# A change to a kernel

A Trainium2 kernel in Tile. Each change is traced through the code before it is run; then its result is given, and at the end why.

## The inputs

From the reference program:

~~~python
D_MODEL = 1024
BATCH = 1
SEQ = 256
DEPTH = 2
CTX_LEN = 256
GRID_W = 64
EPS = 1e-6
MLSTM_HEADS = 4
MLSTM_HEAD_DIM = D_MODEL // 8
MLSTM_WIDTH = MLSTM_HEADS * MLSTM_HEAD_DIM
MLSTM_CHUNK = 128
FORGET_BIAS = 4.0
SGU_GROUPS = 4
SGU_WIDTH = D_MODEL // 4
SGU_CHUNK = 128
CONV_WIDTH = D_MODEL // 4
CONV_K = 31
MIX_WIDTH = MLSTM_WIDTH + SGU_WIDTH + CONV_WIDTH
FFN_HIDDEN = int(math.ceil(8 * D_MODEL / 3 / 256)) * 256
Q_OFF = 0
K_OFF = MLSTM_WIDTH
V_OFF = 2 * MLSTM_WIDTH
O_OFF = 3 * MLSTM_WIDTH
GATE_OFF = 4 * MLSTM_WIDTH
SGU_OFF = GATE_OFF + 4 * MLSTM_HEADS
CONV_OFF = SGU_OFF + 2 * SGU_WIDTH
IN_COLS = CONV_OFF + 2 * CONV_WIDTH
HEAD_DIM = 64
N_HEADS = D_MODEL // HEAD_DIM
HEADS_A = N_HEADS // 2
HEADS_B = N_HEADS - HEADS_A
GQA_GROUP = 4
KV_A = HEADS_A // GQA_GROUP
KV_B = HEADS_B // GQA_GROUP
WINDOW = 128
Q_BLOCK = 128
HEADS_C = D_MODEL // (2 * HEAD_DIM)
FFN_HIDDEN_2 = ((8 * D_MODEL // 3 + 255) // 256) * 256
ROPE_THETA = 10000.0
NEG_INF = -1e30
def setup_inputs(seed=0):
    out = dict(first_inputs(seed))
    for name, value in second_inputs(seed + 1).items():
        if name != "x":
            out[name + "_2"] = value
    return out
def setup_inputs(seed=0):
    import zlib
    import numpy as np
    out = dict(_drawn_inputs(seed))
    spreads = {}
    factors = {'norm1_g': 5.265,
     'mlstm_g': 8.0,
     'sgu_ln_g': 8.0,
     'sgu_ln_b': 8.0,
     'sgu_b': 8.0,
     'conv_b': 8.0,
     'conv_ln_g': 8.0,
     'conv_ln_b': 8.0,
     'norm2_g': 6.511,
     'final_g': 2.76,
     'norm_mix_w_2': 8.0,
     'norm_ffn_w_2': 6.717,
     'ev_qn_a_2': 8.0,
     'ev_kn_a_2': 8.0,
     'ev_qn_b_2': 8.0,
     'ev_kn_b_2': 8.0,
     'ev_sink_a_2': 8.0,
     'od_qn_2': 8.0,
     'od_kn_2': 8.0,
     'od_lq1_2': 64.0,
     'od_lk1_2': 64.0,
     'od_lq2_2': 4.819,
     'od_lk2_2': 53.261,
     'od_subln_2': 64.0}
    for name, (base, spread) in spreads.items():
        noise = np.random.default_rng([zlib.crc32(name.encode()), seed]).standard_normal(out[name].shape)
        drawn = base * np.exp(spread * noise) if base else spread * noise
        out[name] = __import__('jax').numpy.asarray(drawn.astype(out[name].dtype))
    for name, factor in factors.items():
        out[name] = (out[name] * factor).astype(out[name].dtype)
    return out
~~~

## The kernel

This version passes the check below. Parts that the changes do not touch are left out, as marked.

~~~python
import math
from contextlib import ExitStack
import numpy as np
import concourse.bass as bass
import concourse.tile as tile
from concourse import mybir
F32 = mybir.dt.float32
F32R = mybir.dt.float32r
I32 = mybir.dt.int32
AF = mybir.ActivationFunctionType
ALU = mybir.AluOpType
AX = mybir.AxisListType
PSUM = bass.MemoryType.PSUM
D = 1024
KT = 8
T = 512
EPS = 1e-6
HID = 2816
HT = 22
HALF = 11
NEG = -1e30
CTX = (0, 256)
LAT = (256, 512)
ALL = (0, 512)
PV = {}
# ... lines 26 to 30 left out
NPV = _off
RV = {"bv": (0, 512), "bs": (512, 256), "slg": (768, 256), "slb": (1024, 256)}
NRV = 1280
# ... lines 34 to 36 left out
CS = {"ident": (0, 128), "mf": (128, 128), "mb": (256, 128)}
NCS = 384
CG = {"sel": (0, 512), "reset": (512, 512)}
NCG = 1024
GN = {(0, 0, 1): 0, (0, 1, 1): 1, (0, 0, 2): 2, (0, 1, 2): 3, "final": 4,
      (1, 0, 1): 5, (1, 1, 1): 6, (1, 0, 2): 7, (1, 1, 2): 8}
IN1 = ["gates", "k0", "k1", "k2", "k3", "q0", "q1", "q2", "q3", "V0", "V1", "a0", "g0", "a1", "g1", "u0", "u1", "S0",
       "o0", "o1", "o2", "o3"]
LOW = 300
LOWC = 600
HSB = 3
LOWN = 300
SMM = 0
STOP = 2
TAIL = 2
HEAD = 2
PTACT = True
MANUAL = False
LATE = 4
RATE = {"ev": 0.6, "evo": 1.5, "od": 1.8}
RS = 2
START = (5, 6)
PE_C = [1, 3, 4]
PACE = {"m1": 1.5, "o": 0.5, "f00": 5.0, "d00": 4.0, "f01": 1.5, "d01": 1.0, "f10": 1.0, "d10": 1.0}
DO = lambda names: [("do", t) for t in names.split()]
PLAN = [DO("a0 g0") + [("low", LOWC, "conv", 0)] + DO("a1 g1") + [("low", LOWC, "conv", 1)] + DO("S0") + [("low", LOWN, "sgu_norm")]
        + DO("k2 k3 q0 q1 q2 q3 V0 V1") + [("low", LOW, "mods")]
        + [("step", 0, 0, True, True, True)] + DO("u0") + [("step", 1, 1, True, True, True)] + DO("u1")
        + [("low", LOWN, "sgu_mix", 0), ("low", LOWN, "sgu_mix", 1), ("low", LOWN, "conv_norm"), ("step", 1, 0, False, True, True)]
        + DO("o0") + [("step", 0, 1, False, True, True)] + DO("o1") + [("step", 2, 0, False, True, True)]
        + DO("o2 o3") + [("post", 1), ("post", 0), ("step", 3, 1, False, True, True), ("split",)]
        + [("step", 3, 0, False, False, True), ("step", 2, 1, False, False, True), ("post", 3), ("post", 2), ("out",)],
        DO("k2 k3 q0 q1 q2 q3 V0 V1") + [("step", 0, 0, True, True, False)] + DO("a0") + [("step", 1, 1, True, True, False)] + DO("g0")
        + [("step", 1, 0, False, True, False)] + DO("a1") + [("step", 0, 1, False, True, False)] + DO("g1") + [("conv", 0)] + DO("o0 o1")
        + [("step", 2, 0, False, True, True)] + DO("o2 o3") + [("conv", 1), ("step", 3, 1, False, True, True)] + DO("u0 u1")
        + [("step", 3, 0, False, False, True)] + DO("S0") + [("step", 2, 1, False, False, True), ("conv_norm",), ("sgu_norm",),
        ("sgu_mix", 0), ("sgu_mix", 1), ("post", 3), ("post", 2)]]
EV = ["k", "v", "qa0", "qa1", "qb0", "qb1"]
OD = ["k0", "q0", "k1", "q1", "k2", "q2", "k3", "q3", "v0", "v1", "v2", "v3"]
class Net:
    def __init__(self, ctx, tc, i, o, dbg=None):
        self.tc, self.nc, self.i, self.o, self.dbg = tc, tc.nc, i, o, dbg or {}
        nc = self.nc
        self.glob = ctx.enter_context(tc.tile_pool(name="glob", bufs=1))
        self.wp = ctx.enter_context(tc.tile_pool(name="wp", bufs=3))
        self.mp = ctx.enter_context(tc.tile_pool(name="mp", bufs=2))
        self.np_ = ctx.enter_context(tc.tile_pool(name="np", bufs=2))
        self.ps = ctx.enter_context(tc.tile_pool(name="ps", bufs=3, space=PSUM))
# ... lines 85 to 90 left out
        self.cols = g.tile([128, 4 * KT], F32, name="cols")
        nc.sync.dma_start(out=self.cols, in_=i["ccol"])
        nc.scalar.activation(out=self.cols, in_=self.cols, func=AF.Silu)
        self.cst = g.tile([128, NCS], F32, name="cst")
        nc.sync.dma_start(out=self.cst, in_=i["cst"])
        self.ident = self.C("ident")
        self.gn = g.tile([128, 9, KT], F32, name="gn")
        nc.sync.dma_start(out=self.gn, in_=i["gn"])
        self.mb_t = g.tile([128, 4, 48], F32, name="modb")
        nc.sync.dma_start(out=self.mb_t, in_=i["modb"])
        self.cv = [None, None]
        self.xT = [g.tile([128, T], F32, name=f"xT{k}") for k in range(KT)]
        self.ones = g.tile([128, 128], F32, name="ones")
        nc.vector.memset(self.ones, 1.0)
        self.aH = [g.tile([128, T], F32R, name=f"aH{k}") for k in range(KT)]
        self.aL = [g.tile([128, T], F32R, name=f"aL{k}") for k in range(KT)]
    def C(self, name):
        o, w = CS[name]
        return self.cst[:, o:o + w]
    def cvec(self, b, s):
        nc = self.nc
        t = self.cv[s] = self.mp.tile([128, D], F32, tag="cv", name=f"cv{b}{s}")
        nc.sync.dma_start(out=t, in_=self.i["cvec"][2 * b + s:2 * b + s + 1, :].to_broadcast([128, D]))
        nc.scalar.activation(out=t, in_=t, func=AF.Silu)
    def cvecs(self, b):
        for s in range(2):
            self.cvec(b, s)
    def mod_new(self, b, l):
        self.mod[b, l] = self.glob.tile([128, 2, 48], F32, name=f"mod{b}{l}")
        for w in (1, 2):
            self.modA[b, l, w] = self.glob.tile([128, 2, KT], F32, name=f"modA{b}{l}{w}")
    def mod_gain(self, b, l, c, s):
        wh = 1 if c == 1 else 2
        self.nc.vector.scalar_tensor_tensor(out=self.modA[b, l, wh][:, s, :], in0=self.mvec(b, l, c, s), scalar=1.0,
                                            in1=self.gn[:, GN[b, l, wh], :], op0=ALU.add, op1=ALU.mult)
    def mod_tile(self, b, l, j, streams, w=None):
        nc = self.nc
        m = self.mod[b, l]
        if w is None:
            w = self.mp.tile([128, D], F32, tag="mw", bufs=2, name=f"mw{b}{l}{j}")
        nc.sync.dma_start(out=w, in_=self.i["modw"][b, l, j])
        for s in streams:
            junk = self.mp.tile([128, D], mybir.dt.bfloat16, tag="junk", bufs=1, name="junk")
# ... lines 134 to 139 left out
    def mods_pe(self, c, room, pr, pm, between=None):
        nc = self.nc
        for k in range(KT):
            if between is not None:
                between(k)
            w = room()
            nc.sync.dma_start(out=w, in_=self.i["modn"][PE_C.index(c), k])
            for h in range(2):
                nc.tensor.matmul(out=pr[32 * h:32 * h + 2, :], lhsT=self.cols[:, 2 * k:2 * k + 2], rhs=w[:, 512 * h:512 * h + 512],
                                 start=k == 0, stop=k == KT - 1)
        row = room()
        for h in range(2):
            nc.scalar.copy(out=row[0:2, 512 * h:512 * h + 512], in_=pr[32 * h:32 * h + 2, :])
        for j in range(KT):
            nc.tensor.transpose(out=pm[:, 2 * j:2 * j + 2], in_=row[0:2, 128 * j:128 * j + 128], identity=self.ident[0:2, 0:2])
        m = self.mod[0, 0][:, :, 8 * c:8 * c + 8]
        nc.vector.tensor_tensor(out=m, in0=pm[:, 0:16].rearrange("p (j s) -> p s j", s=2),
                                in1=self.mb_t[:, 0, 8 * c:8 * c + 8].unsqueeze(1).to_broadcast([128, 2, KT]), op=ALU.add)
        if c in (1, 4):
            wh = 1 if c == 1 else 2
            gn = self.gn[:, GN[0, 0, wh], :].unsqueeze(1).to_broadcast([128, 2, KT])
            nc.vector.scalar_tensor_tensor(out=self.modA[0, 0, wh], in0=m, scalar=1.0, in1=gn, op0=ALU.add, op1=ALU.mult)
    def start(self):
        nc = self.nc
        with ExitStack() as ctx:
            mf = ctx.enter_context(self.tc.tile_pool(name="mf", bufs=4))
            pp = ctx.enter_context(self.tc.tile_pool(name="nps", bufs=1, space=PSUM))
            pc, pb, pr, pm = [pp.tile([128, T], F32, name=n) for n in ("npc", "npb", "pr", "pm")]
            self.cvec(0, 1)
            self.cvec(0, 0)
            acc = None
            for k in range(KT):
                nc.sync.dma_start(out=self.xT[k], in_=self.i["xT"][:, k, :])
                sq = mf.tile([128, T], F32, tag="sq", name="sq")
                nc.scalar.activation(out=sq, in_=self.xT[k], func=AF.Square)
                if acc is None:
                    acc = sq
                elif k < KT - 1:
                    a2 = mf.tile([128, T], F32, tag="sqa", name="sqa")
                    nc.vector.tensor_tensor(out=a2, in0=acc, in1=sq, op=ALU.add)
                    acc = a2
            def between(k):
                if k == RS:
                    self.rstd_rows([acc, sq], T, 1.0 / D, pc, pb)
                self.mod_tile(0, 0, k, (1, 0), mf.tile([128, D], F32, tag="mw", name=f"mw00{k}"))
                if k in START:
                    self.pre.append(self.weights(self.i["win1"][0][len(self.pre)]))
            self.mods_pe(1, lambda: mf.tile([128, D], F32, tag="mn", name="mn"), pr, pm, between)
            for s, cols in ((1, CTX), (0, LAT)):
                for k in range(KT):
                    self.apply(self.xT, k, cols, self.modA[0, 0, 1][:, s, k:k + 1], self.mod[0, 0][:, s, k:k + 1], pb[:, cols[0]:cols[1]])
    def mod_queue(self, b, l, tiles, streams):
        for j in tiles:
            self.bg.append((len(streams), lambda j=j: self.mod_tile(b, l, j, streams), (b, l, j // 8)))
    def work(self, n):
        self.credit = min(self.credit + n, 2.0 * n + 4.0)
        while self.bg and self.credit >= self.bg[0][0]:
            c, fn, _ = self.bg.pop(0)
            self.credit -= c
            if self.fence is None or c == 0:
                fn()
            else:
                with self.tc.issue_after(self.fence):
                    fn()
    def need(self, key):
        while any(x[2] == key for x in self.bg):
            self.credit = self.bg[0][0]
            self.work(0.0)
    def mvec(self, b, l, c, s):
        return self.mod[b, l][:, s, 8 * c:8 * c + 8]
    def rsq(self, x, n, scale, alone=False):
        nc = self.nc
        t_ = lambda nm: self.np_.tile([128, 8], F32, tag=nm, name=nm)[:, :n]
# ... lines 213 to 215 left out
        if alone and self.long is not None:
            self.tc.add_manual_dep(r.ins, self.long.name, mybir.DependencyInfo(mybir.DependencyClass.NoSync, mybir.DependencyReason.DATA),
# ... lines 218 to 225 left out
    def rstd_rows(self, sqs, n, scale, pc, pb):
        nc = self.nc
        nt = n // 128
        for t in range(nt):
            for i, sq in enumerate(sqs):
                nc.tensor.matmul(out=pc[:, t:t + 1], lhsT=sq[:, 128 * t:128 * t + 128], rhs=self.ones[:, 0:1],
                                 start=i == 0, stop=i == len(sqs) - 1)
        y = self.rsq(pc[:, :nt], nt, scale, True)
        dg = self.np_.tile([128, T], F32, tag="dg", bufs=1, name="dg")
        for t in range(nt):
            nc.vector.tensor_scalar(out=dg[:, 128 * t:128 * t + 128], in0=self.ident, scalar1=y[:, t:t + 1], scalar2=None, op0=ALU.mult)
        nc.tensor.matmul(out=pb[:, :n], lhsT=self.ones, rhs=dg[:, :n], start=True, stop=True)
    def rstd(self, src, cols, pc, pb):
# ... lines 239 to 242 left out
        for k in range(KT):
            sq = self.np_.tile([128, 256], F32, tag="sq", bufs=3, name="sq")
# ... lines 245 to 249 left out
            else:
                a2 = self.np_.tile([128, 256], F32, tag="sqa", name="sqa")
# ... lines 252 to 254 left out
    def norm(self, src, cols, A, B, room=None):
        nc = self.nc
        c0, c1 = cols
        n = c1 - c0
        with ExitStack() as ctx:
            if room is None:
                pp = ctx.enter_context(self.tc.tile_pool(name="nps", bufs=1, space=PSUM))
                room = lambda nm: pp.tile([128, T], F32, name=nm)
            pc, pb = room("npc"), room("npb")
            self.rstd(src, cols, pc, pb)
            for k in range(KT):
                self.apply(src, k, cols, A[:, k:k + 1], B[:, k:k + 1], pb[:, :n])
    def apply(self, src, k, cols, a, b, pb):
        nc = self.nc
        c0, c1 = cols
        t = self.np_.tile([128, 256], F32, tag="xn", name="xn")[:, :c1 - c0]
        hi, lo = self.aH[k][:, c0:c1], self.aL[k][:, c0:c1]
        nc.vector.scalar_tensor_tensor(out=t, in0=src[k][:, c0:c1], scalar=a, in1=pb, op0=ALU.mult, op1=ALU.mult)
        nc.scalar.activation(out=hi, in_=t, func=AF.Identity, bias=b, scale=1.0)
        self.fence = nc.vector.scalar_tensor_tensor(out=lo, in0=t, scalar=b, in1=hi, op0=ALU.add, op1=ALU.subtract).ins
    def split_plain(self, x, hi, lo):
        self.nc.scalar.copy(out=hi, in_=x)
        self.fence = self.nc.vector.tensor_tensor(out=lo, in0=x, in1=hi, op=ALU.subtract).ins
    def weights(self, src, n=1024):
        nc = self.nc
        pool, tg = self.wsrc[self.wcount % len(self.wsrc)]
        self.wcount += 1
        kw = {} if not tg else {"bufs": 1}
        raw = pool.tile([128, 1024], F32, tag="raw" + tg, name="raw", **kw)
        nc.sync.dma_start(out=raw[:, :n], in_=src)
        hi = pool.tile([128, 1024], F32R, tag="hi" + tg, name="whi", **kw)
        nc.scalar.copy(out=hi[:, :n], in_=raw[:, :n])
        lo = pool.tile([128, 1024], F32R, tag="lo" + tg, name="wlo", **kw)
        nc.vector.tensor_tensor(out=lo[:, :n], in0=raw[:, :n], in1=hi[:, :n], op=ALU.subtract)
        return hi, lo
    def more_weights(self, pool, n):
        self.wsrc = [(self.wp, "")] * 3 + [(pool, f"x{j}") for j in range(n)]
        self.wcount = 0
    def less_weights(self):
        self.wsrc = [(self.wp, "")]
    def mm3(self, out, wh, wl, xh, xl, start, stop):
        mm = self.nc.tensor.matmul
        mm(out=out, lhsT=wh, rhs=xh, start=start, stop=False)
        mm(out=out, lhsT=wh, rhs=xl, start=False, stop=False)
        mm(out=out, lhsT=wl, rhs=xh, start=False, stop=stop)
    def accA(self, outs, ws, xs, cols, first=True, last=True):
        c0, c1 = cols
        H, L = xs
        n = len(H)
        for k in range(n):
            q = slice(128 * k, 128 * k + 128)
            for out, w in zip(outs, ws):
                self.mm3(out, w[0][:, q], w[1][:, q], H[k][:, c0:c1], L[k][:, c0:c1], first and k == 0, last and k == n - 1)
    def accB(self, out, ws, t):
        for k in range(KT):
            w, q = ws[k // 4], slice(256 * (k % 4), 256 * (k % 4) + 256)
            xh, xl = self.aH[k][:, 128 * t:128 * t + 128], self.aL[k][:, 128 * t:128 * t + 128]
            self.mm3(out, xh, xl, w[0][:, q], w[1][:, q], k == 0, k == KT - 1)
    def mm_tile(self, name="mm"):
        return self.ps.tile([128, T], F32, tag="mm", name=name)
    @staticmethod
    def order(n, colsets, head, tail):
        if len(colsets) == 1:
            return [(j, colsets[0]) for j in range(n)]
        out = [(j, c) for c in colsets for j in range(head)]
        out += [(j, ALL) for j in range(head, n - tail)]
        out += [(j, c) for c in colsets for j in range(n - tail, n)]
        return out
    def residual(self, j, ps, cols, gains):
        nc = self.nc
        c0, c1 = cols
        for s, (a, b) in ((1, CTX), (0, LAT)):
            a, b = max(a, c0), min(b, c1)
            if a < b:
                r = nc.vector.scalar_tensor_tensor(out=self.xT[j][:, a:b], in0=ps[:, a - c0:b - c0],
                                                   scalar=gains[s][:, j:j + 1], in1=self.xT[j][:, a:b],
                                                   op0=ALU.mult, op1=ALU.add)
                self.fence = r.ins
    def out_proj(self, src, colsets, gains, pace, after=None):
        ws = {}
        gains = self.gains(gains)
        for j, cols in self.order(KT, colsets, 0, TAIL):
            if j not in ws:
                ws[j] = self.weights(src[j])
            n = cols[1] - cols[0]
            p = self.mm_tile("po")
            self.accA([p[:, :n]], [ws[j]], (self.aH, self.aL), cols)
            self.residual(j, p, cols, gains)
            if after is not None and j == KT - 1 and cols == CTX:
                after()
            self.work(pace)
    def ffn(self, gu, dn, colsets, gains, phase, after=None):
# ... lines 347 to 349 left out
        with self.tc.tile_pool(name="ffn", bufs=1) as fp:
# ... lines 351 to 354 left out
            for hf in range(2):
                tg = "" if both else str(hf) + "_"
                hH = [fp.tile([128, w_h], F32R, tag=f"hH{tg}{i}", name=f"hH{i}") for i in range(HALF)]
                hL = [fp.tile([128, w_h], F32R, tag=f"hL{tg}{i}", name=f"hL{i}") for i in range(HALF)]
                hs.append((hH, hL))
                ws = {}
                for i, cols in self.order(HALF, colsets, HEAD if hf == 0 else 0, 0):
# ... lines 362 to 372 left out
                    sg = fp.tile([128, T], F32, tag="sg", bufs=2, name="sg")
                    nc.scalar.activation(out=sg[:, :n], in_=pg[:, :n], func=AF.Silu)
                    h = fp.tile([128, T], F32, tag="hf", bufs=2, name="hf")
# ... lines 376 to 385 left out
    def down(self, dns, colsets, gains, hs, pace, skew, after=None):
# ... lines 387 to 390 left out
        for j, cols in (self.order(KT, colsets, 0, TAIL if skew else 0) if both else [(j, LAT) for j in range(KT)]):
            c0, c1 = cols if both else (0, 256)
            p = self.mm_tile("pd")
            for n, (q, a, b) in enumerate(todo):
                if (j, n) not in ws:
                    ws[j, n] = self.weights(dns[q][j][:, 128 * a:128 * b], 128 * (b - a))
                H, L = hs[q]
# ... lines 398 to 403 left out
    def mixer1(self, l, pace):
        nc, tc = self.nc, self.tc
        last = l == 1
        with ExitStack() as ctx:
            mx = ctx.enter_context(tc.tile_pool(name="mx", bufs=1))
            pp = ctx.enter_context(tc.tile_pool(name="pp", bufs=1, space=PSUM))
            pv = mx.tile([128, NPV], F32, name="pv")
            nc.sync.dma_start(out=pv, in_=self.i["pv1"][l])
            sel = mx.tile([128, 512], F32, name="sel")
            nc.sync.dma_start(out=sel, in_=self.i["cstg"][:, 0:512])
            rv = mx.tile([128, NRV], F32, name="rv")
            nc.sync.dma_start(out=rv, in_=self.i["rv1"][l:l + 1, :].to_broadcast([128, NRV]))
            sgb = mx.tile([128, 2, 128], F32, name="sgb")
            nc.sync.dma_start(out=sgb, in_=self.i["sgub"][l])
            sws = mx.tile([128, 4, 128], F32, name="sws")
            nc.sync.dma_start(out=sws, in_=self.i["sguw"][l])
            def V(name, j=0):
                return pv[:, PV[name][0] + j:PV[name][0] + j + 1]
            def R(name):
                return rv[:, RV[name][0]:RV[name][0] + RV[name][1]]
            def temp(name):
                return mx.tile([128, T], F32, tag="tmp", bufs=2, name=name)
            qT = mx.tile([128, 4, T], F32, name="qT")
            kT = mx.tile([128, 4, T], F32, name="kT")
            va = mx.tile([128, 4, 4, 129], F32, name="va")
            nc.vector.memset(va[:, :, :, 128:129], 1.0)
            so = [mx.tile([128, T], F32, name=f"so{h}") for h in range(4)]
            uT = [mx.tile([128, T], F32, name=f"uT{h}") for h in range(2)]
            vs = mx.tile([128, 4, 256], F32, name="vs")
            cv = [mx.tile([128, T], F32, name=f"cv{h}") for h in range(2)]
            pc = [mx.tile([128, 286], F32, name=f"pc{h}") for h in range(2)]
            px0 = mx.tile([128, 4, 94], F32, name="px0")
            px1 = mx.tile([128, 640], F32, name="px1")
# ... lines 437 to 444 left out
            RT = mx.tile([128, T], F32, name="RT")
            MW = mx.tile([128, T], F32, name="MW")
            cols = mx.tile([128, 4, 100], F32, name="cols")
            en = mx.tile([128, 4, 36], F32, name="en")
# ... lines 449 to 452 left out
            def interior(j):
                lat = px0[:, :, 15:79] if j == 0 else px1[:, 192:448].rearrange("p (r w) -> p r w", r=4)
                return pc[j][:, 15:271], lat
            def rows4(ap):
                return ap.rearrange("p (r w) -> p r w", r=4)
# ... lines 458 to 509 left out
            with tc.tile_pool(name="gp", bufs=1) as gp:
                G = gp.tile([36, T], F32, name="G")
                FG = gp.tile([36, T], F32, name="FG")
                reset = gp.tile([36, T], F32, name="reset")
# ... lines 514 to 522 left out
                tmp = gp.tile([36, T], F32, name="g_t")
# ... lines 524 to 529 left out
                bc = gp.tile([36, T], F32, name="bc")
# ... lines 531 to 535 left out
                d0 = gp.tile([36, T], F32, name="d0")
# ... lines 537 to 540 left out
                M = MW[0:36, :]
# ... lines 542 to 547 left out
                mi = gp.tile([36, 4], F32, name="mi")
# ... lines 549 to 555 left out
                for c in range(4):
                    p = self.ps.tile([128, T], F32, tag="aux", bufs=1, name="ptr")
# ... lines 558 to 560 left out
            tp = ctx.enter_context(tc.tile_pool(name="tp", bufs=1))
            Cst = [tp.tile([128, 4, 129], F32, name=f"Cst{d_}") for d_ in range(2)]
            hs, sts = {}, {}
            def tokens(c):
                return slice(128 * c, 128 * c + 128)
            def big(name, bufs=2):
                return tp.tile([128, 4, 128], F32, tag=name, bufs=bufs, name=name)
            def step(c, d_, first, update, output):
# ... lines 569 to 571 left out
                def spread(r):
                    pb = pp.tile([128, 4, 128], F32, tag="bc", name="pb")
                    for h in range(4):
                        nc.tensor.matmul(out=pb[:, h, :], lhsT=sel[r:r + 4, 128 * h:128 * h + 128], rhs=MW[r:r + 4, tokens(c)],
                                         start=True, stop=True)
                    return pb
                pb = spread(row)
                E = big("E")
# ... lines 580 to 584 left out
                if not first:
# ... lines 586 to 588 left out
                    dec = tp.tile([128, 4], F32, tag="dec", bufs=2, name="dec")
                    nc.vector.tensor_copy(out=dec, in_=wb[:, :, tl])
                if update:
                    p = self.ps.tile([128, T], F32, tag="aux", bufs=1, name="pkn")
# ... lines 593 to 597 left out
                if output:
                    if c not in sts:
                        sts.clear()
                        st = pp.tile([128, 4, 128], F32, tag="st", name="st")
                        for h in range(4):
                            nc.tensor.matmul(out=st[:, h, :], lhsT=kT[:, h, tokens(c)], rhs=qT[:, h, tokens(c)],
                                             start=True, stop=True)
                        sts[c] = st
                    nc.vector.tensor_tensor(out=E, in0=sts[c], in1=E, op=ALU.mult)
                    if not first:
                        nc.vector.tensor_tensor(out=wb, in0=qT[:, :, tokens(c)], in1=wb, op=ALU.mult)
                    nm = pp.tile([128, 4, 256], F32, tag="nu", name="nm")
                    for h in range(4):
                        nc.tensor.matmul(out=nm[:, h, 0:129], lhsT=E[:, h, :], rhs=va[:, c, h, :], start=True, stop=first)
                        if not first:
                            nc.tensor.matmul(out=nm[:, h, 0:129], lhsT=wb[:, h, :], rhs=Cst[d_][:, h, :], start=False, stop=True)
                    den = tp.tile([128, 4], F32, tag="den", bufs=2, name="den")
                    nc.scalar.activation(out=den, in_=nm[:, :, 128], func=AF.Abs)
# ... lines 616 to 625 left out
                if update:
                    U = pp.tile([128, 4, 256], F32, tag="nu", name="U")
                    for h in range(4):
                        nc.tensor.matmul(out=U[:, h, 0:129], lhsT=ks[:, h, :], rhs=va[:, c, h, :], start=True, stop=True)
                    if first:
                        nc.vector.tensor_copy(out=Cst[d_], in_=U[:, :, 0:129])
# ... lines 632 to 635 left out
            def post(c):
# ... lines 637 to 639 left out
                ss = tp.tile([128, 4], F32, tag="pss", bufs=2, name="pss")
# ... lines 641 to 643 left out
                p = self.ps.tile([128, T], F32, tag="aux", bufs=1, name="pht")
# ... lines 645 to 650 left out
            def taps(ct, out, src_, ks_):
                for n_, k_ in enumerate(ks_):
                    w = V("cw", ct * 31 + k_)
                    if n_ == 0:
                        nc.vector.tensor_scalar(out=out, in0=src_(k_), scalar1=w, scalar2=V("cb", ct), op0=ALU.mult, op1=ALU.add)
                    else:
                        stt(out=out, in0=src_(k_), scalar=w, in1=out, op0=ALU.mult, op1=ALU.add)
            def conv(ct):
                if not last:
                    taps(ct, cv[ct][:, 0:256], lambda k_: pc[ct][:, k_:k_ + 256], range(31))
                if ct == 0:
                    taps(0, rows4(cv[0][:, 256:512]), lambda k_: px0[:, :, k_:k_ + 64], range(31))
                else:
                    taps(1, cv[1][:, 256:512], lambda k_: px1[:, 64 * (k_ - 12):64 * (k_ - 12) + 256], range(12, 19))
            def conv_norm():
                p = self.ps.tile([128, T], F32, tag="aux", bufs=1, name="pcm")
# ... lines 667 to 674 left out
                pc_ = self.ps.tile([128, T], F32, tag="aux", bufs=1, name="pcv")
                pb_ = pp.tile([128, T], F32, tag="bc", name="pcb")
# ... lines 677 to 680 left out
            def sgu_norm():
# ... lines 682 to 684 left out
                mv = tp.tile([128, 4, 2], F32, name="mv")
                for t in toks:
                    st6 = tp.tile([128, 6], F32, tag="st6", bufs=2, name="st6")
# ... lines 688 to 696 left out
            def sgu_mix(ct):
                p = self.ps.tile([128, T], F32, tag="aux", bufs=1, name="psg")
                for t in toks:
                    for e in range(2):
                        g = 2 * ct + e
                        nc.tensor.matmul(out=p[64 * e:64 * e + 64, 128 * t - c0:128 * t - c0 + 128],
                                         lhsT=vs[:, t, 64 * g:64 * g + 64], rhs=sws[:, g, :], start=True, stop=True)
                nt = n_x // 128
                y = temp("ysg")
# ... lines 706 to 708 left out
                nc.vector.tensor_tensor(out=uT[ct][:, c0:c1], in0=uT[ct][:, c0:c1], in1=y[:, :n_x], op=ALU.mult)
            def low(n, *item):
                with tc.high_priority(offset=-n):
                    f[item[0]](*item[1:])
            def mods():
                for c in (3, 4):
                    pr = self.mm_tile("pr")
                    self.mods_pe(c, lambda: self.mp.tile([128, D], F32, tag="mw", bufs=2, name="mn"), pr, pr)
            ys = so + uT + cv
            def split(cs):
                for k, y in enumerate(ys):
                    self.split_plain(y[:, cs[0]:cs[1]], self.aH[k][:, cs[0]:cs[1]], self.aL[k][:, cs[0]:cs[1]])
            def out():
                self.out_proj(self.i["wout"][0], [CTX], (0, 0, 1), PACE["o"])
                self.layer_norm(0, 0, 2, CTX, lambda nm: pp.tile([128, T], F32, tag="bc" if nm == "npc" else "st", name=nm))
            f = {"low": low, "mods": mods, "do": do, "step": step, "post": post, "conv": conv, "conv_norm": conv_norm,
                 "split": lambda: split(CTX), "out": out, "sgu_norm": sgu_norm, "sgu_mix": sgu_mix}
            for p_ in PLAN[l]:
                f[p_[0]](*p_[1:])
            split(LAT)
    def rows2(self, mx):
        rows = mx.tile([128, NR2], F32, name="rows")
        self.nc.sync.dma_start(out=rows, in_=self.i["rv2"].to_broadcast([128, NR2]))
        self.rot = mx.tile([128, 256], F32, name="rot")
        self.nc.sync.dma_start(out=self.rot, in_=self.i["rot"])
        return rows
    def tables(self, mx, rows, names, tag, scale=1.0):
        nc = self.nc
        n = len(names)
        C = mx.tile([128, 2, n, 64], F32, name=f"tC{tag}")
        S = mx.tile([128, 2, n, 64], F32, name=f"tS{tag}")
        W = mx.tile([128, n, 64], F32, name=f"tW{tag}")
# ... lines 741 to 750 left out
        if n == 1:
            C, S, W = C.to_broadcast([128, 2, 4, 64]), S.to_broadcast([128, 2, 4, 64]), W.to_broadcast([128, 4, 64])
        return C, S, W.unsqueeze(1).to_broadcast([128, 2, 4, 64])
    def ahead(self, srcs):
        nxt = None
        for src in srcs:
            w, nxt = nxt, self.weights(src)
            if w is not None:
                yield w
        yield nxt
# ... lines 761 to 775 left out
    def fill_late(self, n):
        fs, self.late = self.late[:n], self.late[n:]
        for f in fs:
            for _ in f():
                yield 0.43
    def stream(self, *parts):
        for part in parts:
            n, had = 0, len(self.late)
            for c in part:
                yield c
                n += 1
                if n == LATE and had:
                    yield from self.fill_late(had)
            if had and n < LATE:
                yield from self.fill_late(had)
    def weave(self, main, fill, rate):
        debt = 0.0
        for c in main:
            debt += c * rate
            while debt > 0.0:
                d = next(fill, None)
                if d is None:
                    break
                debt -= d
    def drain(self, fill):
        for _ in fill:
            pass
    @staticmethod
    def pipe(units):
        seq = []
        for u in list(units) + [None] * 4:
            seq.append(u)
            for st, lag in ((0, 0), (1, 2), (2, 3), (3, 4)):
                if len(seq) > lag and seq[-1 - lag] is not None:
                    f, cost = seq[-1 - lag][st]
                    if f is not None:
                        f()
                        yield cost
    def qk(self, mx, pp, p, tab, rotate, kind, dst):
        nc = self.nc
        C, S, W = tab
        sq = mx.tile([128, 8, 64], F32, tag="q_sq", bufs=1, name="q_sq")
        nc.scalar.activation(out=sq, in_=p.rearrange("p (g d) -> p g d", d=64), func=AF.Square)
        ss = mx.tile([128, 8], F32, tag="q_ss", bufs=2, name="q_ss")
        nc.vector.tensor_reduce(out=ss, in_=sq, axis=AX.X, op=ALU.add)
        y = self.rsq(ss, 8, 1.0 / 64.0)
        t1 = mx.tile([128, 8, 64], F32, tag="q_t1", bufs=2, name="q_t1")
# ... lines 823 to 832 left out
        if kind == "q":
            st = mx.tile([128, 8, 2, 64], F32R, tag="q_st", bufs=2, name="q_st")
            nc.scalar.copy(out=st[:, :, 0, :], in_=t1)
            nc.vector.tensor_tensor(out=st[:, :, 1, :], in0=t1, in1=st[:, :, 0, :], op=ALU.subtract)
            def late():
                for t in range(2):
                    self.turned(pp, [st[:, 4 * t + h, :, :] for h in range(4)], dst[:, :, 128 * t:128 * t + 128])
                    yield
            return late
        sts = []
        for t in range(2):
            st = mx.tile([128, 4, 4, 64], F32R, tag="q_st", bufs=2, name="k_st")
# ... lines 845 to 848 left out
        def late():
            for t in range(2):
                for e in range(2):
                    self.turned(pp, [sts[t][:, h, 2 * e:2 * e + 2, :] for h in range(4)], dst[e][:, :, 128 * t:128 * t + 128])
                    yield
        return late
    def turn_tile(self, pp, name):
        self.tcount = 1 - self.tcount
        if self.tcount:
            return pp.tile([128, 4, 128], F32, tag="pt", name=name)
        return self.ps.tile([128, T], F32, tag="aux", bufs=1, name=name).rearrange("p (h d) -> p h d", h=4)
    def turned(self, pp, srcs, dst):
        nc = self.nc
        pt = self.turn_tile(pp, "ptq")
        for h, a in enumerate(srcs):
            nc.tensor.transpose(out=pt[:, h, :], in_=a.bitcast(F32).rearrange("p e d -> p (e d)"), identity=self.ident)
        nc.scalar.copy(out=dst, in_=pt)
    def scores(self, pp, q, ks, n):
        self.scount += 1
        S = self.mm_tile("S") if SMM and self.scount % SMM == 0 else pp.tile([128, T], F32, tag="S", bufs=2, name="S")
        nc = self.nc
        nc.tensor.matmul(out=S[:, :n], lhsT=q, rhs=ks[0][:, :n], start=True, stop=False)
        nc.tensor.matmul(out=S[:, :n], lhsT=q, rhs=ks[1][:, :n], start=False, stop=True)
        return S
    def transposed(self, mx, pp, P, nk, on_act):
        nc = self.nc
        pt = self.turn_tile(pp, "ptp")
        for kc in range(nk):
            nc.tensor.transpose(out=pt[:, kc, :], in_=P[:, 128 * kc:128 * kc + 128], identity=self.ident)
        PT = mx.tile([128, 4, 128], F32, tag="P", bufs=5, name="PT")
        (nc.scalar.copy if on_act else nc.vector.tensor_copy)(out=PT[:, :nk, :], in_=pt[:, :nk, :])
        return PT
    def even(self):
        nc, tc = self.nc, self.tc
        with ExitStack() as ctx:
            mx = ctx.enter_context(tc.tile_pool(name="mx", bufs=1))
            pp = ctx.enter_context(tc.tile_pool(name="pp", bufs=1, space=PSUM))
# ... lines 886 to 890 left out
            nsink = mx.tile([128, 8], F32, name="nsink")
            nc.vector.tensor_scalar(out=nsink, in0=sink, scalar1=-1.0, scalar2=None, op0=ALU.mult)
            ks = [mx.tile([128, 4, T], F32R, name=f"ks{e}") for e in range(2)]
            vN = mx.tile([128, 4, 256], F32, name="vN")
            y32 = [mx.tile([128, T], F32, name=f"y32_{k}") for k in range(KT)]
# ... lines 896 to 899 left out
            def chunk(nme, toks):
                if nme[0] == "q" and nme not in qs:
                    qs[nme] = mx.tile([128, 4, T], F32R, tag="qs", bufs=2, name="qs")
                def done(pr, p):
                    sl = slice(256 * pr, 256 * pr + 256)
                    if nme == "v":
                        nc.scalar.copy(out=vN[:, 2 * pr:2 * pr + 2, :], in_=p.rearrange("p (t d) -> p t d", t=2))
                    elif nme == "k":
                        return self.qk(mx, pp, p, tabs["k"], pr == 1, "k", [k_[:, :, sl] for k_ in ks])
                    else:
                        return self.qk(mx, pp, p, tabs[nme[:2]], pr == 1, "q", qs[nme][:, :, sl])
                return self.chunk(ws, toks, done)
            mf, mb = self.C("mf"), self.C("mb")
            def units(g, t):
                nk = 2 if t < 2 else 4
                n = 128 * nk
                G = {}
                def unit(e):
                    h = 4 * g + e
                    U = {}
                    def first():
                        if e == 0:
                            G["sm"] = mx.tile([128, 4], F32, tag="sm", bufs=3, name="sm")
                            G["nm"] = mx.tile([128, 4], F32, tag="nmx", bufs=3, name="nmx")
                        S = self.scores(pp, qs[EV[2 + g]][:, e, 128 * t:128 * t + 128], [k_[:, g, :] for k_ in ks], n)
# ... lines 925 to 931 left out
                        U["P"] = mx.tile([128, T], F32, tag="P", bufs=5, name="P")
                        nc.scalar.activation(out=U["P"][:, :n], in_=S[:, :n], func=AF.Exp, bias=m1, scale=1.0,
                                             accum_out=G["sm"][:, e:e + 1])
                    def second():
                        U["PT"] = self.transposed(mx, pp, U["P"], nk, PTACT or e % 2)
                    def third():
                        if e == 0:
                            G["po"] = pp.tile([128, 4, 64], F32, tag="po", name="pov")
# ... lines 940 to 946 left out
                        if g < 2:
                            es = mx.tile([128, 4], F32, tag="es", bufs=2, name="es")
# ... lines 949 to 952 left out
                        G["oN"] = mx.tile([128, 4, 64], F32, tag="oN", bufs=2, name="oN")
                        nc.vector.tensor_tensor(out=G["oN"], in0=po, in1=sm.unsqueeze(2).to_broadcast([128, 4, 64]), op=ALU.mult)
                    def fourth():
                        pt = self.turn_tile(pp, "pto")
                        for a in range(2):
                            nc.tensor.transpose(out=pt[:, a, :], in_=G["oN"][:, 2 * a:2 * a + 2, :].rearrange("p h d -> p (h d)"),
                                                identity=self.ident)
                            nc.scalar.copy(out=y32[2 * g + a][:, 128 * t:128 * t + 128], in_=pt[:, a, :])
                    return (first, 0.11 * nk), (second, 0.06 * nk), (third, 0.21 * nk), (fourth if e == 3 else None, 0.15)
                return [unit(e) for e in range(4)]
            def split(cols):
                c0, c1 = cols
                for k in range(KT):
                    self.split_plain(y32[k][:, c0:c1], self.aH[k][:, c0:c1], self.aL[k][:, c0:c1])
            with ExitStack() as man:
# ... lines 968 to 974 left out
                self.drain(self.pipe(units(3, 0) + units(3, 1)))
                split(CTX)
                fill = self.out_stream(ws, range(KT), CTX, (1, 0, 1))
                self.weave(self.pipe(units(3, 2) + units(3, 3)), fill, RATE["evo"])
                split(LAT)
                self.drain(fill)
                self.layer_norm(1, 0, 2, CTX, lambda nm: pp.tile([128, T], F32, tag="S", bufs=2, name=nm))
                self.drain(self.out_stream(ws, range(KT), LAT, (1, 0, 1)))
    def out_stream(self, ws, js, cols, gains):
        n = cols[1] - cols[0]
        gains = self.gains(gains)
        for j in js:
            p = self.mm_tile("po")
            w = next(ws)
            for k in range(KT):
                q = slice(128 * k, 128 * k + 128)
                self.mm3(p[:, :n], w[0][:, q], w[1][:, q], self.aH[k][:, cols[0]:cols[1]], self.aL[k][:, cols[0]:cols[1]], k == 0, k == KT - 1)
                if k % 2:
                    yield 0.64
            self.residual(j, p, cols, gains)
    def odd(self):
        nc, tc = self.nc, self.tc
        lam_init = 0.8 - 0.6 * math.exp(-0.3 * 1)
        with ExitStack() as ctx:
            mx = ctx.enter_context(tc.tile_pool(name="mx", bufs=1))
            pp = ctx.enter_context(tc.tile_pool(name="pp", bufs=1, space=PSUM))
            rows = self.rows2(mx)
            tabs = {"k": self.tables(mx, rows, ("ok",), "k"), "q": self.tables(mx, rows, ("oq",), "q", 0.125)}
            lam = mx.tile([128, 2], F32, name="lam")
            lj = mx.tile([128, 64], F32, name="lj")
            for a in range(2):
                o1, o2 = R2[f"l{2 * a + 1}"][0], R2[f"l{2 * a + 2}"][0]
                nc.vector.tensor_tensor_reduce(out=lj, in0=rows[:, o1:o1 + 64], in1=rows[:, o2:o2 + 64], scale=1.0, scalar=0.0,
                                               op0=ALU.mult, op1=ALU.add, accum_out=lam[:, a:a + 1])
            nc.scalar.activation(out=lam, in_=lam, func=AF.Exp)
            nlam = mx.tile([128, 1], F32, name="nlam")
            nc.vector.tensor_tensor(out=nlam, in0=lam[:, 1:2], in1=lam[:, 0:1], op=ALU.subtract)
            nc.vector.tensor_scalar(out=nlam, in0=nlam, scalar1=-lam_init, scalar2=None, op0=ALU.add)
            sub = mx.tile([128, 128], F32, name="sub")
            o, w_ = R2["sub"]
            nc.vector.tensor_scalar(out=sub, in0=rows[:, o:o + w_], scalar1=1.0 - lam_init, scalar2=None, op0=ALU.mult)
            y32 = [mx.tile([128, 256], F32, name=f"y32_{k}") for k in range(KT)]
            lim = float(np.finfo(np.float32).max) / 4096.0
            K = {}
            ws = self.ahead([self.i["win3"][2 * OD.index(f"{n}{j}") + e] for j in range(4) for n in "kqv" for e in range(2)]
                            + [self.i["wout"][3][j] for j in range(KT)])
            def chunk(nme, j):
                sl = lambda pr: slice(256 * pr, 256 * pr + 256)
                if nme == "k":
                    ks = K["k", j] = [mx.tile([128, 4, T], F32R, tag=f"ks{e}", bufs=2 if e == 0 else 1, name=f"ks{e}") for e in range(2)]
                    return self.chunk(ws, (0, 1, 2, 3), lambda pr, p: self.qk(mx, pp, p, tabs["k"], pr == 1, "k", [k_[:, :, sl(pr)] for k_ in ks]))
                if nme == "q":
                    q = K["q", j] = mx.tile([128, 4, 256], F32R, tag="qs", bufs=1, name="qs")
                    return self.chunk(ws, (2, 3), lambda pr, p: self.qk(mx, pp, p, tabs["q"], True, "q", q))
                vN = K["v", j] = mx.tile([128, 4, 256], F32, tag="vN", bufs=2, name="vN")
                def done(pr, p):
                    nc.scalar.copy(out=vN[:, 2 * pr:2 * pr + 2, :], in_=p.rearrange("p (t d) -> p t d", t=2))
                return self.chunk(ws, (0, 1, 2, 3), done)
            def units(j, t):
                G = {}
                def unit(e):
                    U = {"P": []}
                    def first(a):
                        if a == 0:
                            U["sm"] = mx.tile([128, 2], F32, tag="sm", bufs=4, name="sm")
                            U["nm"] = mx.tile([128, 2], F32, tag="nmx", bufs=4, name="nmx")
                        S = self.scores(pp, K["q", j][:, 2 * e + a, 128 * t:128 * t + 128], [k_[:, 2 * e + a, :] for k_ in K["k", j]], T)
                        m1 = U["nm"][:, a:a + 1]
                        nc.vector.tensor_reduce(out=m1, in_=S, axis=AX.X, op=ALU.max, negate=True)
                        P = mx.tile([128, T], F32, tag="P", bufs=5, name="P")
                        nc.scalar.activation(out=P, in_=S, func=AF.Exp, bias=m1, scale=1.0, accum_out=U["sm"][:, a:a + 1])
                        U["P"].append(P)
                        if a == 0:
# ... lines 1048 to 1053 left out
                    def second():
                        U["PT"] = self.transposed(mx, pp, U["P"][0], 4, True)
                    def third():
                        if e == 0:
                            G["po"] = pp.tile([128, 2, 128], F32, tag="po", name="pov")
# ... lines 1059 to 1064 left out
                        ab = mx.tile([128, 2, 128], F32, tag="ab", bufs=1, name="ab")
# ... lines 1066 to 1068 left out
                        ss = mx.tile([128, 2], F32, tag="o_ss", bufs=2, name="o_ss")
                        nc.vector.tensor_reduce(out=ss, in_=ab, axis=AX.X, op=ALU.add)
                        ok = mx.tile([128, 2], F32, tag="o_ok", bufs=2, name="o_ok")
# ... lines 1072 to 1075 left out
                        oN = G["oN"] = mx.tile([128, 2, 128], F32, tag="oN", bufs=2, name="oN")
                        nc.vector.tensor_tensor(out=oN, in0=po, in1=ok.unsqueeze(2).to_broadcast([128, 2, 128]), op=ALU.mult)
                        nc.vector.tensor_tensor(out=oN, in0=oN, in1=sub.unsqueeze(1).to_broadcast([128, 2, 128]), op=ALU.mult)
                    def fourth():
                        pt = self.turn_tile(pp, "pto")
                        for a in range(2):
                            nc.tensor.transpose(out=pt[:, a, :], in_=G["oN"][:, a, :], identity=self.ident)
                            nc.scalar.copy(out=y32[2 * j + a][:, 128 * t:128 * t + 128], in_=pt[:, a, :])
# ... lines 1084 to 1101 left out
    def layer_norm(self, b, l, which, cols, room=None):
        sh = 0 if which == 1 else 3
        self.need((b, l, sh + 1))
        s = 1 if cols == CTX else 0
        self.norm(self.xT, cols, self.modA[b, l, which][:, s, :], self.mvec(b, l, sh, s), room)
    def gains(self, key):
        b, l, which = key
        c = 2 if which == 1 else 5
        self.need((b, l, c))
        return [self.mvec(b, l, c, s) for s in range(2)]
    def dumpx(self, name):
        if name in self.dbg:
            for k in range(KT):
                self.nc.sync.dma_start(out=self.dbg[name][:, k, :], in_=self.xT[k])
    def dumpa(self, name):
        if name in self.dbg:
            for k in range(KT):
                for a in range(0, T, 256):
                    t = self.np_.tile([128, 256], F32, tag="xn", name="dbg")
                    self.nc.vector.tensor_tensor(out=t, in0=self.aH[k][:, a:a + 256], in1=self.aL[k][:, a:a + 256], op=ALU.add)
                    self.nc.sync.dma_start(out=self.dbg[name][:, k, a:a + 256], in_=t)
    def run(self, stop=None):
        nc, i = self.nc, self.i
        both = [CTX, LAT]
        for b in range(2):
            for l in range(2):
                self.mod_new(b, l)
        self.start()
        self.mod_queue(0, 0, range(16, 24), (0, 1))
        self.mixer1(0, PACE["m1"])
        self.mod_queue(0, 0, range(40, 48), (0, 1))
        self.mod_queue(0, 1, range(0, 16), (0, 1))
        self.mod_queue(0, 1, range(16, 48), (0,))
        self.bg.append((0, lambda: self.cvecs(1), None))
        self.mod_queue(1, 0, range(48), (0, 1))
        self.mod_queue(1, 1, range(0, 16), (0, 1))
        self.mod_queue(1, 1, range(16, 48), (0,))
        self.out_proj(i["wout"][0], [LAT], (0, 0, 1), PACE["o"])
        self.layer_norm(0, 0, 2, LAT)
        self.ffn(i["wgu"][0], i["wdn"][0], both, (0, 0, 2), "00", lambda: self.layer_norm(0, 1, 1, CTX))
        self.dumpx("x00")
        if stop == "x00":
# ... lines 1144 to 1151 left out
        self.layer_norm(0, 1, 2, LAT)
        self.ffn(i["wgu"][1], i["wdn"][1], [LAT], (0, 1, 2), "01", lambda: self.layer_norm(1, 0, 1, CTX))
        self.dumpx("x01")
        if stop == "x01":
            return
        with self.tc.tile_pool(name="nps", bufs=1, space=PSUM) as pp:
            pc = pp.tile([128, T], F32, name="npc")
            pb = pp.tile([128, T], F32, name="npb")
# ... lines 1160 to 1168 left out
        self.layer_norm(1, 0, 2, LAT)
        self.ffn(i["wgu"][2], i["wdn"][2], both, (1, 0, 2), "10", lambda: self.layer_norm(1, 1, 1, CTX))
        self.dumpx("x10")
        if stop == "x10":
# ... lines 1173 to 1179 left out
def lay(inp):
# ... lines 1181 to 1214 left out
    cl = np.tile(np.arange(64, dtype=np.float32), rows)
# ... lines 1216 to 1223 left out
    Q, K, V, O, GT, SG, CV = 0, 512, 1024, 1536, 2048, 2064, 2576
# ... lines 1225 to 1232 left out
        def tile_(t):
            if t == "gates":
                return gates
            o = base[t[0]] + 128 * int(t[1])
            return w[:, o:o + 128]
# ... lines 1238 to 1280 left out
def build(tc, i, o, dbg=None, stop=None):
    with ExitStack() as ctx:
        Net(ctx, tc, i, o, dbg).run(stop)
def kernel(**inputs):
    import concourse.bacc as bacc
    from concourse.bass_utils import run_bass_kernel_spmd
    nc = bacc.Bacc("TRN2", target_bir_lowering=False, num_devices=1)
    arrays, i = {}, {}
    for name, a in lay(inputs).items():
        arrays["in_" + name] = a
        i[name] = nc.dram_tensor("in_" + name, a.shape, mybir.dt.from_np(a.dtype), kind="ExternalInput").ap()
    o = {"out": nc.dram_tensor("out_0", (128, KT, 256), F32, kind="ExternalOutput").ap()}
# ... lines 1293 to 1298 left out
~~~

## The check

Each version is built for the chip and then run in the instruction-level simulator with its race detector on. The run must end, and the outputs must be finite and agree with the reference within bounds. A version can fail by a data race, a semaphore race, a deadlock, NaN or inf, wrong values, a read of memory that it has not written, or a refusal by the build. The simulator fills memory that was never written with NaN and refuses most reads of bytes that still belong to an earlier tile. Tile gives a tile its slot at its first write; tiles of one tag take their slots in the order in which the code first writes them, while other ready work may be reordered; a deadlock over slots is found when the kernel is built.

## Change 1, to the kernel above

~~~diff
--- before.py
+++ after.py
@@ -44,6 +44,7 @@
        "o0", "o1", "o2", "o3"]
 LOW = 300
 LOWC = 600
+MPE = (4,)
 HSB = 3
 LOWN = 300
 SMM = 0
@@ -57,14 +58,15 @@
 RS = 2
 START = (5, 6)
 PE_C = [1, 3, 4]
-PACE = {"m1": 1.5, "o": 0.5, "f00": 5.0, "d00": 4.0, "f01": 1.5, "d01": 1.0, "f10": 1.0, "d10": 1.0}
+PACE = {"m1": 0.0, "o": 0.5, "f00": 5.0, "d00": 4.0, "f01": 1.5, "d01": 1.0, "f10": 1.0, "d10": 1.0}
 DO = lambda names: [("do", t) for t in names.split()]
-PLAN = [DO("a0 g0") + [("low", LOWC, "conv", 0)] + DO("a1 g1") + [("low", LOWC, "conv", 1)] + DO("S0") + [("low", LOWN, "sgu_norm")]
-        + DO("k2 k3 q0 q1 q2 q3 V0 V1") + [("low", LOW, "mods")]
-        + [("step", 0, 0, True, True, True)] + DO("u0") + [("step", 1, 1, True, True, True)] + DO("u1")
-        + [("low", LOWN, "sgu_mix", 0), ("low", LOWN, "sgu_mix", 1), ("low", LOWN, "conv_norm"), ("step", 1, 0, False, True, True)]
-        + DO("o0") + [("step", 0, 1, False, True, True)] + DO("o1") + [("step", 2, 0, False, True, True)]
-        + DO("o2 o3") + [("post", 1), ("post", 0), ("step", 3, 1, False, True, True), ("split",)]
+W1 = 4.0
+PLAN = [DO("a0 g0") + [("low", LOWC, "conv", 0)] + DO("a1 g1") + [("low", LOWC, "conv", 1)] + DO("S0")
+        + DO("k2 k3 q0 q1 q2 q3 V0 V1")
+        + [("step", 0, 0, True, True, True)] + DO("u0") + [("step", 1, 1, True, True, True), ("sgu_norm",), ("work", W1)] + DO("u1")
+        + [("step", 1, 0, False, True, True), ("work", W1)] + DO("o0") + [("step", 0, 1, False, True, True), ("conv_norm",), ("work", W1)] + DO("o1")
+        + [("step", 2, 0, False, True, True), ("sgu_mix", 0), ("sgu_mix", 1), ("work", W1)]
+        + DO("o2 o3") + [("low", LOW, "mods"), ("post", 1), ("post", 0), ("work", W1), ("step", 3, 1, False, True, True), ("split",), ("work", W1)]
         + [("step", 3, 0, False, False, True), ("step", 2, 1, False, False, True), ("post", 3), ("post", 2), ("out",)],
         DO("k2 k3 q0 q1 q2 q3 V0 V1") + [("step", 0, 0, True, True, False)] + DO("a0") + [("step", 1, 1, True, True, False)] + DO("g0")
         + [("step", 1, 0, False, True, False)] + DO("a1") + [("step", 0, 1, False, True, False)] + DO("g1") + [("conv", 0)] + DO("o0 o1")
@@ -711,7 +713,7 @@
                 with tc.high_priority(offset=-n):
                     f[item[0]](*item[1:])
             def mods():
-                for c in (3, 4):
+                for c in MPE:
                     pr = self.mm_tile("pr")
                     self.mods_pe(c, lambda: self.mp.tile([128, D], F32, tag="mw", bufs=2, name="mn"), pr, pr)
             ys = so + uT + cv
@@ -722,7 +724,7 @@
                 self.out_proj(self.i["wout"][0], [CTX], (0, 0, 1), PACE["o"])
                 self.layer_norm(0, 0, 2, CTX, lambda nm: pp.tile([128, T], F32, tag="bc" if nm == "npc" else "st", name=nm))
             f = {"low": low, "mods": mods, "do": do, "step": step, "post": post, "conv": conv, "conv_norm": conv_norm,
-                 "split": lambda: split(CTX), "out": out, "sgu_norm": sgu_norm, "sgu_mix": sgu_mix}
+                 "work": self.work, "split": lambda: split(CTX), "out": out, "sgu_norm": sgu_norm, "sgu_mix": sgu_mix}
             for p_ in PLAN[l]:
                 f[p_[0]](*p_[1:])
             split(LAT)
@@ -1101,7 +1103,8 @@
                 self.drain(self.out_stream(ws, range(KT), LAT, (1, 1, 1)))
     def layer_norm(self, b, l, which, cols, room=None):
         sh = 0 if which == 1 else 3
-        self.need((b, l, sh + 1))
+        for c in (sh, sh + 1):
+            self.need((b, l, c))
         s = 1 if cols == CTX else 0
         self.norm(self.xT, cols, self.modA[b, l, which][:, s, :], self.mvec(b, l, sh, s), room)
     def gains(self, key):
@@ -1127,7 +1130,7 @@
             for l in range(2):
                 self.mod_new(b, l)
         self.start()
-        self.mod_queue(0, 0, range(16, 24), (0, 1))
+        self.mod_queue(0, 0, range(16, 32), (0, 1))
         self.mixer1(0, PACE["m1"])
         self.mod_queue(0, 0, range(40, 48), (0, 1))
         self.mod_queue(0, 1, range(0, 16), (0, 1))
~~~

### Trace

**Step 1. The hunks.**
- Constants: `MPE = (4,)` is new, `PACE["m1"]` goes from 1.5 to 0.0, and `W1 = 4.0` is new.
- `PLAN[0]`: `sgu_norm`, `conv_norm` and both `sgu_mix` leave `low` and move later. `mods` moves behind `o2 o3`. Six `("work", W1)` entries appear. Tags involved: `aux` (1 slot), `bc` (1), `mm` (3), `mw` (2), `junk` (1), `tmp` (2).
- `mods`: loop over `MPE`, so only chunk 4 goes through `mods_pe`.
- `f`: gains `"work": self.work`.
- `layer_norm`: needs chunks `sh` and `sh + 1`.
- `run`: the first `mod_queue` covers 16..31, so columns 24..31 of `mod[0,0]` come from `mod_tile`.

**Step 2. Who writes chunk 3 of `mod[0,0]` now?**
Previously `mods_pe(3, ...)` wrote `self.mod[0, 0][:, :, 24:32]`. That call is gone. `mod_queue(0, 0, range(16, 32), (0, 1))` appends 16 entries of cost 2; entries 24..31 carry the key (0,0,3). The reader is `layer_norm(0, 0, 2, CTX, ...)` inside `out`, through `mvec(0, 0, 3, 1)`. The body of `mod_tile` is partly left out. Its printed part loads `modw[b, l, j]` and loops over `streams`, with `m = self.mod[b, l]`; chunk 2 uses the same call with the same streams.

**Step 3. Can the reader be traced before the writer?**
Starting the six calls with zero leftover credit, the first `work(4.0)` gives `min(0 + 4, 12) = 4`, two tiles (16, 17), credit 0. The fourth ends with tile 23, the fifth runs 24 and 25, the sixth 26 and 27. The initial credit is in `__init__`, left out; it can only shift these counts. Between them the projection calls use a pace of 0: `min(credit, 4.0)`, which adds nothing.

In `out`, `gains((0,0,1))` needs (0,0,2), which is already empty or gets flushed. `out_proj` adds 0.5 per trip; over eight trips that may pop about two more. Then `need((0,0,3))` sets credit to 2.0, `work(0.0)` keeps `min(2.0, 4.0) = 2.0`, and one tile is popped per pass until 31 is out. The added loop over `(sh, sh + 1)` closes this before `self.norm` is traced.

**Step 4. Chunk 4 and its gain.**
`mods` still calls `mods_pe(4, ...)`. `PE_C.index(4)` is 2, so `modn[2, k]` is read for k = 0..7. `c in (1, 4)` holds and `wh = 2`, so `modA[0,0,2]` is written for both streams. The bias slice is `mb_t[:, 0, 32:40]`. `need((0,0,4))` finds no key and returns, but `("low", LOW, "mods")` stands earlier in the plan than `("out",)`, so the write is traced first and Tile orders the read. `high_priority` changes priority only. Chunk 5 is queued as 40..47 after `mixer1`, and its first reader is the `ffn` through gains (0,0,2), later again.

**Step 5. Does the slower pace starve any other reader?**
With pace 0 in layer 1 too, if that call uses it (those lines of `run` are left out), fewer tiles have run when mixer 1 ends. Every printed use goes through `gains` or `layer_norm`, both of which flush. For (0,1), chunk 3 has stream 0 only, and `layer_norm(0, 1, 2, LAT)` reads s = 0. For (0,1,0) the new `need` flushes tiles 0..7, queued ahead of 8..15. A cost-0 `cvecs(1)` at the head gives credit 0; it is popped because 0 >= 0, and the next pass sets 2 or 1. The loop ends.

**Step 6. Does `cvecs(1)` replace the conditioning vector too early?**
The queue is FIFO, and `cvecs(1)` is appended after all entries of b = 0. Tiles 24..31 are appended before `mixer1`, so they see the `cv` tiles of batch 0. The two `cv` slots are rewritten only after those readers, which Tile's releases order.

**Step 7. Slot order of `mw` and `junk`.**
Code order is now: mod tiles 16..23, perhaps mixed with 24, then eight `mn` loads and `row` in `mods`, then further mod tiles. Could low-priority `mn` tiles hold up tile 26 while something in `mods` waits on tile 26? The inputs of `mods_pe` are `cols`, `modn`, `mb_t`, `gn`, `ident` and one `mm` slot, none produced by later code. Each `mn` tile is freed by its two matmuls. `row` is the ninth allocation and is freed by the eight transposes. Nothing is held across two later allocations of the tag, so no cycle forms.

**Step 8. The fence edges.**
`work` wraps `fn()` in `issue_after(self.fence)`. During the early plan the fence is the last `apply` of `start`; after `("split",)` it is the last `split_plain` subtraction. That one depends on the last of `ys`, `cv[1]`, traced earlier, conv and `conv_norm` included. Each edge points back in code order, and so does the order of first writes within a tag, so these two alone cannot close a loop.

**Step 9. PSUM tile `pr` doubles as `pm`.**
Matmuls write `pr[0:2]` and `pr[32:34]`, `nc.scalar.copy` reads both into `row`, and the transposes write columns 0..15 of the same tile. The transposes read `row` and overwrite the tile that both copies read, so they follow the copies. The two matmul groups lie in different quadrants; the Trainium skill's PSUM page states that `first_mm` clears bits per bank and written quadrant, so neither group clears the other. VectorE then reads `pm[:, 0:16]`, a single PSUM input.

**Step 10. The moved normalisations: are their inputs traced first?**
`sgu_norm` follows `S0`. `sgu_mix(0)` and `(1)` follow `u0`, `u1` and `sgu_norm`, so `uT` and `vs` are complete. `conv_norm` follows both `conv` calls, `conv` 0 after a0 g0 and `conv` 1 after a1 g1. `split` reads `so`, `uT`, `cv`; the mixes and `conv_norm` precede it. Columns of `uT` projected late? `u1` stands two steps before the mixes. Internal lines of these functions are left out, and the change does not touch them.

**Step 11. `aux`, `bc`, `st` and `tmp` with one or two slots.**
`conv_norm` now takes `aux` twice and `bc` once between step (0,1) and `o1`. `aux` tiles of a step (`pkn`) and of `post` (`pht`) are local to their call. `pb` in `step` is used only inside that step. The one tile kept between calls is `sts[c]` on tag `st`; the moved blocks print no `st` allocation. `conv_norm` waits for the low-priority `conv` taps, and later `aux` users queue behind it. That costs time but the taps need only `pc`, `px0`, `px1` and `pv`. Execution in code order frees every slot before its successor.

**Step 12. Space and legality.**
No tile, tag or shape is added, so SBUF and PSUM totals stand. No new operand kind appears. `("work", W1)` unpacks to `self.work(4.0)`, a valid signature, and `self.work` is defined. `MPE` is a global set before use.

**Step 13. Weighing.**
No place followed reaches a fault. The riskiest new access is the read of `mod[0,0]` chunk 3 by the context norm in `out`, with only about half of its tiles popped by then. It is closed by `for c in (sh, sh + 1): self.need((b, l, c))`. The remaining doubt sits in the hidden part of `mod_tile` and in slot order under low-priority work. The forecast is that the version should pass.

Verdict before the run: it passes the check (chance of passing: 88 in 100).

### Result

The version passed the check.

## Why change 1 passed

A near version read memory that it had not written, or went out of bounds:

~~~text
RuntimeError: Attempt to read data for sbuf tensor mod00_105 (id: 35) accessed memory that's uninitialized
~~~

From that version to this one:

~~~diff
--- before.py
+++ after.py
@@ -1104,5 +1104,6 @@
     def layer_norm(self, b, l, which, cols, room=None):
         sh = 0 if which == 1 else 3
-        self.need((b, l, sh + 1))
+        for c in (sh, sh + 1):
+            self.need((b, l, c))
         s = 1 if cols == CTX else 0
         self.norm(self.xT, cols, self.modA[b, l, which][:, s, :], self.mvec(b, l, sh, s), room)
~~~

The easiest place to break is chunk 3 of `mod[0, 0]`. `MPE = (4,)` removes its old writer, `mods_pe(3, ...)`. Columns 24 to 31 now come only from `mod_queue(0, 0, range(16, 32), (0, 1))`, at cost 2 each. If credit starts at 0, the six `("work", W1)` entries pop two each, 16 to 27, and the eight `self.work(pace)` calls of `out_proj` at 0.5 pop 28 and 29. Tiles 30 and 31 are still queued when `out` calls `self.layer_norm(0, 0, 2, CTX, ...)`, which reads them through `self.mvec(b, l, sh, s)` with `sh = 3`.

The near version calls only `self.need((b, l, sh + 1))`. Chunk 4 is written by `mods_pe`, so no queued entry has that key and nothing is flushed. Its message names `mod00_105` as uninitialized, which fits this read; likely the first bad columns are 30 and 31, since the message gives none. `for c in (sh, sh + 1): self.need((b, l, c))` pops the queue until key (0, 0, 3) is gone, before `self.norm`.

The deciding rule comes from the code: Tile orders a read only after writes already issued in code order, and a queued closure has issued nothing. In the passing kernel above, `for c in (3, 4)` wrote chunk 3 before `out`.

On a chip. No chip run of this version is shown, and a pass in the simulator leaves that open.

The trace in hindsight. The forecast was right. Step 3 decided it: it followed the credits and closed on the added `need`.

Step 13, "only about half of its tiles popped by then": step 3's own counts give 24 to 29, six of eight.

Step 10, "`u1` stands two steps before the mixes": three steps, (1,0), (0,1) and (2,0), stand between.

Step 5, "Every printed use goes through `gains` or `layer_norm`": `start` reads `self.mod[0, 0][:, s, k:k + 1]` directly, after its own `mod_tile` calls.

The starting credit, the body of `mod_tile`, and the inner lines behind steps 10 and 11 were left out. The pass settles, for the build and simulator, the doubts on slot order and on `mod_tile`.

To carry over. When a value moves from an explicit writer to a queue drained by credit, check that each reader flushes the key of every chunk it reads, not only a neighbouring chunk whose key may no longer be queued.
